# A change to a kernel

A Trainium2 kernel in Tile. Each change is traced through the code before it is run; then its result is given, and at the end why.

## The inputs

From the reference program:

~~~python
D_MODEL = 2048
BATCH = 1
SEQ = 256
DEPTH = 2
D_ATTN = D_MODEL
D_SSM = D_MODEL
D_MIX = D_ATTN + D_SSM
HEAD_DIM = 128
N_HEADS_ATTN = D_ATTN // HEAD_DIM
N_KV_GROUPS = 2
HEADS_PER_GROUP = N_HEADS_ATTN // N_KV_GROUPS
KV_WIDTH = N_KV_GROUPS * HEAD_DIM
CMP_BLOCK = 32
CMP_STRIDE = 16
CMP_RATIO = CMP_BLOCK // CMP_STRIDE
CMP_HIDDEN = 256
SLC_BLOCK = 64
N_SELECT = 16
WINDOW = 512
Q_BLOCK = 128
ROPE_THETA = 10000.0
NEG_INF = -1e30
SEL_FORCED = 1e4
SSM_HEAD_DIM = 64
N_HEADS_SSM = D_SSM // SSM_HEAD_DIM
N_SSM_GROUPS = 8
SSM_HEADS_PER_GROUP = N_HEADS_SSM // N_SSM_GROUPS
D_STATE = 128
CONV_WIDTH = 4
CONV_DIM = D_SSM + 2 * N_SSM_GROUPS * D_STATE
SSD_CHUNK = 256
PROJ_WIDTHS = (D_ATTN, KV_WIDTH, KV_WIDTH, KV_WIDTH, KV_WIDTH, KV_WIDTH, KV_WIDTH,
               3 * N_HEADS_ATTN, D_ATTN, CONV_DIM, N_HEADS_SSM, D_SSM)
D_PROJ = sum(PROJ_WIDTHS)
POS_OFFSET_MAX = 4096
kernel_name = "hymba_nsa_mamba2_hybrid"
_first_inputs = setup_inputs
~~~

The reference program's inputs, by name, type and shape:

~~~text
x: float32 [1, 256, 2048]
positions: int32 [1, 256]
norm_w: float32 [2, 2048]
w_in: float32 [2, 2048, 11856]
cmp_pe_k: float32 [2, 32, 128]
cmp_w1_k: float32 [2, 32, 128, 256]
cmp_w2_k: float32 [2, 256, 128]
cmp_pe_v: float32 [2, 32, 128]
cmp_w1_v: float32 [2, 32, 128, 256]
cmp_w2_v: float32 [2, 256, 128]
conv_w: float32 [2, 4, 4096]
conv_b: float32 [2, 4096]
dt_bias: float32 [2, 32]
a_log: float32 [2, 32]
d_skip: float32 [2, 32]
norm_attn_w: float32 [2, 2048]
norm_ssm_w: float32 [2, 2048]
w_out: float32 [2, 4096, 2048]
final_norm_w: float32 [2048]
~~~

## The kernel

This version passes the check below.

~~~python
from contextlib import ExitStack
import numpy as np
import concourse.bacc as bacc
import concourse.bass as bass
import concourse.tile as tile
from concourse import mybir
from concourse._compat import with_exitstack
from concourse.bass_utils import run_bass_kernel_spmd
F32 = mybir.dt.float32
F32R = mybir.dt.float32r
I32 = mybir.dt.int32
AF = mybir.ActivationFunctionType
OP = mybir.AluOpType
SEQ, DM, DEPTH = 256, 2048, 2
NK = DM // 128
EPS = 1e-6
NEG = -1e30
O_Q, O_KC, O_VC, O_KS, O_VS, O_KW, O_VW = 0, 2048, 2304, 2560, 2816, 3072, 3328
O_GATE, O_ZA, O_X, O_B, O_C, O_DT, O_ZS = 3584, 3632, 5680, 7728, 8752, 9776, 9808
P_NW, P_CW, P_CB, P_DS, P_NA, P_NS = 0, 16, 144, 176, 192, 208
P_PE, P_DTB, P_AL, P_FN, NP_ = 224, 288, 320, 352, 368
C_ID, C_MK, C_M2, C_CM, C_RV, C_I4, C_IF, C_SG, NC_ = 0, 128, 512, 768, 800, 801, 833, 834, 835
NF = 4
WARM = (1, 2, 1, 1, 1, 1, 1, 0)
WAITS = [1, 0, 0, 4, 0, 2, 0, 0, 0, 2, 0, 2, 0, 0, 0, 1, 1, 2, 0, 0, 0, 1, 1, 0, 3, 3, 2, 2, 0, 2, 1, 1, 2, 1, 0, 1, 1, 1, 1, 4, 3, 1, 1, 3, 4, 0, 1, 0, 0, 4, 4, 2, 2, 0, 1, 2, 0, 2, 2, 0, 1, 1, 1, 3]
EN = 3
ROPE, SINW = 37, 2
W1S, W1N, W1B = 8, 2, 4
def coltiles():
    t = [("gd", 0)]
    for g in range(8):
        t += [("C", g), ("B", g), ("x", 2 * g), ("x", 2 * g + 1), ("z", 2 * g), ("z", 2 * g + 1)]
    t += [("kc", 0), ("kc", 1), ("vc", 0), ("vc", 1)]
    t += [("q", 0), ("q", 1), ("ks", 0), ("kw", 0), ("ks", 1), ("kw", 1)]
    t += [("vs", 0), ("vw", 0), ("vs", 1), ("vw", 1)]
    for p in range(8):
        if p < 7:
            t += [("q", 2 * p + 2), ("q", 2 * p + 3)]
        t += [("za", 2 * p), ("za", 2 * p + 1)]
    return t
COL0 = {"C": O_C, "B": O_B, "x": O_X, "z": O_ZS, "kc": O_KC, "vc": O_VC, "ks": O_KS,
        "kw": O_KW, "vs": O_VS, "vw": O_VW, "q": O_Q, "za": O_ZA}
def items():
    out = []
    n = 0
    s = None
    tiles = coltiles()
    out += [("p",) + t + (hf,) for hf in range(2) for t in tiles[:NF]]
    for kind, i in tiles[NF:]:
        for hf in range(2):
            out.append(("p", kind, i, hf))
            if kind == "kc" and s is None:
                s = 0
            if s is not None:
                s += 1
                while n < 32 and s >= W1S and n < (s - W1S + W1N) // W1N * W1B:
                    out.append(("w", n // 16, n % 16))
                    n += 1
    tail = out[-4:]
    del out[-4:]
    for half in range(2):
        for d in range(NK):
            out += [("o", d, 2 - 2 * half, half), ("o", d, 3 - 2 * half, half)]
            if half == 0 and d == 1:
                out += tail
    return out
ITEMS = items()
WITEMS = [it for it in ITEMS if it[0] != "w"]
NS = len(WITEMS)
NW1 = 32
@with_exitstack
def body(ctx: ExitStack, tc: tile.TileContext, wst, w1, xin, pos, w2, par, con, y):
    nc = tc.nc
    ACT, DVE, PE, POOL = nc.scalar, nc.vector, nc.tensor, nc.gpsimd
    RS, RA = 5, 1
    FIRST = ((0, 256), (256, 512), (512, 1024))
    NR, NH, NL, LH, LL = 5, 4, 4, 2, 2
    pp = ctx.enter_context(tc.tile_pool(name="pp", bufs=1))
    qq = ctx.enter_context(tc.tile_pool(name="qq", bufs=1, space=bass.MemoryType.PSUM))
    dd = ctx.enter_context(tc.tile_pool(name="dd", bufs=1, space=bass.MemoryType.DRAM))
    ctx.enter_context(tc.manual_schedule())
    cnt = [0]
    def sb(shape, tag, dt=F32, bufs=1):
        cnt[0] += 1
        return pp.tile(shape, dt, tag=tag, name=f"{tag}_{cnt[0]}", bufs=bufs)
    def pst(tag, shape=(128, 512), bufs=1):
        cnt[0] += 1
        return qq.tile(list(shape), F32, tag=tag, name=f"p{tag}_{cnt[0]}", bufs=bufs)
    def W(k):
        for _ in range(WAITS[k]):
            yield
    table = [None]
    def act(out, in_, f=AF.Copy, **kw):
        if f in (AF.Ln, AF.Exp) and table[0] != AF.Exp:
            ACT.preload_act_table_set("natural_log_exp_and_others")
            table[0] = AF.Exp
        elif f in (AF.Silu, AF.Sin):
            table[0] = f
        ACT.activation(out, in_, f, **kw)
    def tt(out, a, b, op):
        DVE.tensor_tensor(out, a, b, op=op)
    def stt(out, a, s, b, op0, op1):
        DVE.scalar_tensor_tensor(out, a, s, b, op0=op0, op1=op1)
    def f(ap):
        return ap.bitcast(F32)
    def lo(out, full, hi):
        tt(out, full, f(hi), OP.subtract)
    def mm(out, lhsT, rhs, start, stop):
        PE.matmul(out, lhsT, rhs, start=start, stop=stop, skip_group_check=True)
    def mm3(out, ah, al, bh, bl, start, stop):
        mm(out, ah, bh, start, False)
        mm(out, ah, bl, False, False)
        mm(out, al, bh, False, stop)
    raw, hi_t, lo_t = {}, {}, {}
    state = {"dma": 0, "hi": 0, "lo": 0}
    def pump_dma():
        while state["dma"] < min(state["lo"] + NR, DEPTH * NS):
            d = state["dma"]
            raw[d] = sb([128, 1024], "wr", bufs=NR)
            nc.sync.dma_start(raw[d], wst[d])
            state["dma"] += 1
    def split(i, part=1024):
        while state["hi"] < min(i + LH + 1, DEPTH * NS):
            j = state["hi"]
            state["hi"] += 1
            hi_t[j] = sb([128, 1024], "wh", F32R, bufs=NH)
            for c in range(0, 1024, part):
                act(hi_t[j][:, c:c + part], raw[j][:, c:c + part])
        while state["lo"] < min(i + LL + 1, DEPTH * NS):
            j = state["lo"]
            state["lo"] += 1
            lo_t[j] = sb([128, 1024], "wl", F32R, bufs=NL)
            for c in range(0, 1024, part):
                lo(lo_t[j][:, c:c + part], raw[j][:, c:c + part], hi_t[j][:, c:c + part])
            pump_dma()
    xw = sb([128, NK + NK * SEQ], "xT")
    nw0 = xw[:, 0:NK]
    xT = xw[:, NK:].rearrange("p (a b) -> p a b", a=NK)
    cst = sb([128, NC_], "con")
    prm = sb([128, NP_], "par")
    attn = sb([128, NK, SEQ], "att")
    reg = attn.rearrange("p a b -> p (a b)")
    posi = sb([128, SEQ], "sin").bitcast(I32)
    def pump_one():
        d = state["dma"]
        raw[d] = sb([128, 1024], "wr", bufs=NR)
        nc.sync.dma_start(raw[d], wst[d])
        state["dma"] += 1
    def load_x(a, b):
        c = NK + SEQ * a if a else 0
        nc.sync.dma_start(xw[:, c:NK + SEQ * b], xin[:, c:NK + SEQ * b])
    raw[0] = sb([128, 1024], "wr", bufs=NR)
    state["dma"] = 1
    for a, b in FIRST:
        nc.scalar.dma_start(raw[0][:, a:b], wst[0][:, a:b])
    load_x(0, 1)
    load_x(1, 4)
    load_x(4, 8)
    pump_one()
    pump_one()
    load_x(8, 12)
    pump_one()
    load_x(12, 16)
    pump_one()
    nc.sync.dma_start(prm, par[0])
    nc.sync.dma_start(cst, con)
    pump_dma()
    ident = cst[:, C_ID:C_ID + 128]
    mk3 = cst[:, C_MK:C_MK + 384]
    ones = cst[:, C_MK + 128:C_MK + 256]
    tri = cst[:, C_MK:C_MK + 128]
    m2 = cst[:, C_M2:C_M2 + 256].rearrange("p (a b) -> p a b", a=2)
    cm = cst[:, C_CM:C_CM + 32].rearrange("p (a b) -> p a b", a=2)
    rv = cst[:, C_RV:C_RV + 1]
    i4 = cst[:, C_I4:C_I4 + 32]
    eps = sb([128, 1], "eps")
    DVE.memset(eps, EPS)
    ACT.preload_act_table_set("natural_log_exp_and_others")
    table[0] = AF.Exp
    sq = [None]
    cosT = sb([128, SEQ], "cos")
    sinT = [None]
    def rope_tables():
        for _ in range(ROPE):
            yield
        x, r = (sb([128, 512], "V", bufs=4) for _ in range(2))
        ang, n, r = x[:, 0:256], x[:, 256:512], r[:, 0:256]
        DVE.tensor_copy(ang, posi)
        sinT[0] = sn = sb([128, SEQ], "sin")
        yield
        DVE.tensor_scalar(ang, ang, cst[:, C_IF:C_IF + 1], None, op0=OP.mult)
        yield
        MG = 12582912.0
        DVE.tensor_scalar(n, ang, float(np.float32(1 / (2 * np.pi))), MG, op0=OP.mult, op1=OP.add)
        yield
        DVE.tensor_scalar(n, n, -MG, None, op0=OP.add)
        yield
        rest = 2 * np.pi
        parts = []
        for bits in (7, 12, 12, 24):
            e = np.floor(np.log2(abs(rest)))
            q = 2.0 ** (e - bits + 1)
            c = np.round(rest / q) * q if bits < 24 else float(np.float32(rest))
            parts.append(float(c))
            rest -= c
        src = ang
        for c in parts:
            stt(r, n, -c, src, OP.mult, OP.add)
            src = r
            yield
        PI = float(np.nextafter(np.float32(np.pi), np.float32(0)))
        DVE.tensor_scalar(r, r, PI, -PI, op0=OP.min, op1=OP.max)
        for _ in range(SINW):
            yield
        act(sn, r, AF.Sin)
        act(ang, r, AF.Sin, scale=0.5)
        yield
        tt(ang, ang, ang, OP.mult)
        yield
        DVE.tensor_scalar(cosT, ang, -2.0, 1.0, op0=OP.mult, op1=OP.add)
        yield
        DVE.tensor_scalar(sn, sn, cst[:, C_SG:C_SG + 1], None, op0=OP.mult)
    one = sb([128, 1], "one", F32R)
    onr = one.to_broadcast([128, 128])
    KT = [sb([128, 2, 2, 272], f"KT{g}", F32R) for g in range(2)]
    VC = [sb([96, 2, 128], f"VC{g}", F32R) for g in range(2)]
    PC = [None]
    for t in KT:
        POOL.memset(f(t[:, :, 0, 256:272]), 0.0)
    hd = sb([128, 2, 128], "hd")
    POOL.memset(hd, 0.0)
    hg = hd.rearrange("p b (g n) -> p b g n", g=2)
    cs = sb([128, 2, 32], "cs")
    dts = sb([128, 2, 32], "dts")
    gates = sb([128, 2, 48], "gates")
    def rms(srcs, n, v, y0, end=False, on=None, w=None):
        ps = pst("t", bufs=2)
        for j, a in enumerate(srcs):
            mm(ps[:, :256], ones if on is None else on, a, j == 0, j == len(srcs) - 1)
        yield from W(w[0]) if w else (None,)
        act(y0, ps[:, :256], AF.Ln, scale=1.0 / n, bias=eps)
        act(y0, y0, AF.Exp, scale=-0.5)
        if end:
            DVE.tensor_scalar(v, ps[:, :256], 1.0 / n, EPS, op0=OP.mult, op1=OP.add)
        else:
            act(v, ps[:, :256], AF.Identity, scale=1.0 / n, bias=eps)
        yield from W(w[1]) if w else (None,)
        stt(v, v, -0.5, y0, OP.mult, OP.mult)
        tt(v, v, y0, OP.mult)
        stt(v, v, 1.5, y0, OP.add, OP.mult)
    def sumsq(x_ap, first):
        if first:
            sq[0] = sb([128, 256], "SQ")
            act(sq[0], x_ap, AF.Square)
        else:
            t = sb([128, 256], "ev")
            act(t, x_ap, AF.Square)
            POOL.tensor_tensor(sq[0], sq[0], t, op=OP.add)
    sides = []
    pending = []
    def tick():
        for s in list(sides):
            try:
                next(s)
            except StopIteration:
                sides.remove(s)
    def after(fn):
        pending.append(fn)
    rr = [None]
    def rmul(dst):
        POOL.tensor_tensor(dst, dst, rr[0], op=OP.mult)
    def evac(ps, dst, mul=True):
        t = sb([128, 256], "ev")
        act(t, ps[:, 256:512])
        tt(dst, ps[:, :256], t, OP.add)
        if mul:
            rmul(dst)
    def scaled(src, wcol, dst):
        act(dst[:, :256], src, scale=wcol)
        stt(dst[:, 256:], src, wcol, f(dst[:, :256]), OP.mult, OP.subtract)
    def rope(u, c, s):
        n = u.shape[-1]
        t = sb([128, 256], "rt")
        t = t[:, :n] if len(u.shape) == 2 else t[:, :u.shape[1] * n].rearrange("p (a b) -> p a b", b=n)
        tt(t[0:64], u[64:128], s[64:128], OP.mult)
        tt(t[64:128], u[0:64], s[0:64], OP.mult)
        tt(u, u, c, OP.mult)
        tt(u, u, t, OP.add)
    wz = sb([128, 512], "za", F32R)
    DVE.memset(f(wz), 0.0)
    pz = pst("b2", (128, 1024))[:, 0:512]
    for _ in range(6):
        mm(pz, wz[:, 0:128], wz, True, True)
    h = [None] * NK
    def make_h(a, b):
        for k in range(a, b):
            h[k] = sb([128, 512], f"h{k}", F32R)
            scaled(xT[:, k], nw0[:, k:k + 1], h[k])
    state["hi"] = state["lo"] = 1
    hi_t[0] = sb([128, 1024], "wh", F32R, bufs=NH)
    lo_t[0] = sb([128, 1024], "wl", F32R, bufs=NL)
    for j, (a, b) in enumerate(FIRST):
        make_h((0, 1, 2)[j], (1, 2, 4)[j])
        act(hi_t[0][:, a:b], raw[0][:, a:b])
        lo(lo_t[0][:, a:b], raw[0][:, a:b], hi_t[0][:, a:b])
    make_h(4, 8)
    split(1 - LH)
    nc.gpsimd.dma_start(posi, bass.AP(tensor=pos.tensor, offset=pos.offset, ap=[[0, 128], [1, SEQ]]))
    xf = xT.rearrange("p a b -> p (a b)")
    def square(c):
        act(reg[:, c:c + 1024], xf[:, c:c + 1024], AF.Square)
    def first_slots(slot):
        if slot < 2:
            make_h(8 + 4 * slot, 12 + 4 * slot)
            square(1024 * slot)
        elif slot == 2:
            square(2048)
            tt(reg[:, 0:1024], reg[:, 0:1024], reg[:, 1024:2048], OP.add)
        elif slot == 3:
            square(3072)
            tt(reg[:, 0:1024], reg[:, 0:1024], reg[:, 2048:3072], OP.add)
        elif slot == 4:
            tt(reg[:, 0:1024], reg[:, 0:1024], reg[:, 3072:4096], OP.add)
            tt(reg[:, 0:512], reg[:, 0:512], reg[:, 512:1024], OP.add)
    sqs = [reg[:, 0:256], reg[:, 256:512]]
    for L in range(DEPTH):
        hn, sn = "hs"[L % 2], "sh"[L % 2]
        nxt = [None] * NK
        ms = [None] * NK
        V = [[None] * 2 for _ in range(2)]
        C = {}
        w1t = []
        def pump_w1(n):
            while len(w1t) < min(n, NW1):
                t = sb([128, 2, 256], "V", bufs=4)
                nc.sync.dma_start(t, w1[L * NW1 + len(w1t)])
                w1t.append(t)
        def gd_side(G):
            while not rr:
                yield
            rmul(G)
            if L == 0:
                act(one, ones[:, 0:1])
            yield from W(27)
            if L == 0:
                sides.append(rope_tables())
            yield from W(28)
            ps = pst("t", bufs=2).rearrange("p (a b) -> p a b", a=4)
            for b in range(2):
                PE.transpose(ps[:, b, :], G[:, b * 128:b * 128 + 128], ident)
            yield from W(29)
            x, e, z, q = (reg[:, 3584 + 64 * j:3648 + 64 * j].rearrange("p (a b) -> p a b", a=2) for j in range(4))
            ea = reg[:, 3840:3872]
            tt(x, ps[:, 0:2, 64:96], prm[:, None, P_DTB:P_DTB + 32].to_broadcast([128, 2, 32]), OP.add)
            act(gates, ps[:, 0:2, 0:48], AF.Exp, scale=-1.0)
            stt(e, x, -1.0, x, OP.mult, OP.max)
            yield from W(30)
            act(e, e, AF.Exp, scale=-1.0)
            act(ea, prm[:, P_AL:P_AL + 32], AF.Exp)
            yield from W(31)
            DVE.tensor_scalar(z, e, 2.0, None, op0=OP.add)
            DVE.reciprocal(z, z)
            tt(z, z, e, OP.mult)
            tt(e, z, z, OP.mult)
            DVE.tensor_scalar(q, e, 1.0 / 15, None, op0=OP.mult)
            yield from W(32)
            for k in (13, 11, 9, 7, 5, 3):
                stt(q, q, 1.0 / k, e, OP.add, OP.mult)
            yield from W(33)
            stt(q, q, 1.0, z, OP.add, OP.mult)
            DVE.tensor_scalar(q, q, 2.0, None, op0=OP.mult)
            stt(dts, x, 0.0, q, OP.max, OP.add)
            stt(z, dts, -1.0, ea[:, None, :].to_broadcast([128, 2, 32]), OP.mult, OP.mult)
            yield from W(34)
            yield from W(35)
            ps = pst("t", bufs=2)
            mm(ps[0:32, 0:256], z[:, 0, :], mk3[:, 0:256], True, False)
            mm(ps[0:32, 128:256], z[:, 1, :], tri, False, True)
            yield from W(36)
            cT = sb([128, 256], "rt")[0:32]
            act(cT, ps[0:32, :256])
            cum = C["cum"] = dd.tile([32, 256], F32, tag="cum", name=f"cum_{L}", bufs=2)
            nc.sync.dma_start(cum, cT)
            yield from W(37)
            ps = pst("t", bufs=2)
            for b in range(2):
                PE.transpose(ps[:, b * 32:b * 32 + 32], cT[:, b * 128:b * 128 + 128], ident[0:32, 0:32])
            yield from W(38)
            DVE.tensor_copy(cs, ps[:, 0:64].rearrange("p (a b) -> p a b", a=2))
            C["gd"] = 1
            yield from W(39)
            yield from W(40)
            DVE.tensor_scalar(gates, gates, 1.0, None, op0=OP.add)
            DVE.reciprocal(gates, gates)
            gv = gates.rearrange("p a (h b) -> p a h b", b=3)
            DVE.tensor_scalar(gv[:, 0, :, 0], gv[:, 0, :, 0], rv, None, op0=OP.mult)
        def conv_side(U, dst, ct):
            while not rr:
                yield
            rmul(U)
            yield from W(41)
            while C.get("conv") == slot:
                yield
            C["conv"] = slot
            w = prm[:, P_CW + 4 * ct:P_CW + 4 * ct + 4]
            act(dst, U, AF.Identity, scale=w[:, 3:4], bias=prm[:, P_CB + ct:P_CB + ct + 1])
            yield from W(42)
            for tap in (2, 1, 0):
                s = 3 - tap
                stt(dst[:, s:], U[:, :256 - s], w[:, tap:tap + 1], dst[:, s:], OP.mult, OP.add)
        def spread_side(g):
            while "cum" not in C:
                yield
            E = C["E", g] = sb([128, 1536], "B", bufs=2).rearrange("p (h l) -> p h l", h=4)
            cum = C["cum"]
            for to, a, b in ((0, 0, 256), (256, 128, 256)):
                src = bass.AP(tensor=cum.tensor, offset=cum.offset + 1024 * g + a,
                              ap=[[0, 128], [256, 4], [1, b - a]])
                nc.sync.dma_start(E[:, :, to:to + b - a], src)
        def ssm_side(g, CV):
            yield from W(0)
            act(CV, CV, AF.Silu)
            yield from W(1)
            while C.get("py", g - 1) < g - 1:
                yield
            bh = sb([128, 2, 256], "Q", F32R, bufs=2)
            act(bh, CV[:, 0:2])
            yield from W(2)
            bl = sb([128, 2, 256], "Q", F32R, bufs=2)
            POOL.tensor_tensor(bl, CV[:, 0:2], f(bh), op=OP.subtract)
            yield from W(3)
            cb = pst("b1")
            for c in (0, 128):
                mm3(cb[:, 2 * c:256 + c], bh[:, 1, c:c + 128], bl[:, 1, c:c + 128], bh[:, 0, c:], bl[:, 0, c:],
                    True, True)
            px = pst("t", bufs=2).rearrange("p (b c) -> p b c", b=2)
            for b in range(2):
                for c in range(2):
                    PE.transpose(px[:, b, c * 128:c * 128 + 128], CV[:, 2 + c, b * 128:b * 128 + 128], ident)
            yield from W(4)
            while "gd" not in C:
                yield
            E = C["E", g]
            cbm = reg[:, 1536:1920]
            tt(cbm, cb[:, :384], mk3, OP.mult)
            xdt = reg[:, 2048:2560].rearrange("p (b h c) -> p b h c", b=2, h=4)
            tt(xdt, px.rearrange("p b (h c) -> p b h c", h=4),
               dts[:, :, 4 * g:4 * g + 4, None].to_broadcast([128, 2, 4, 64]), OP.mult)
            yield from W(5)
            for hh in range(4):
                c = 4 * g + hh
                act(E[:, hh, 0:256], E[:, hh, 0:256], AF.Relu, scale=-1.0, bias=cs[:, 0, c:c + 1])
                act(E[:, hh, 256:384], E[:, hh, 256:384], AF.Relu, scale=-1.0, bias=cs[:, 1, c:c + 1])
                if hh < 3:
                    yield from W(6 + hh)
            yield from W(9)
            act(E, E, AF.Exp, scale=-1.0)
            yield from W(10)
            tt(E[:, 0:EN], E[:, 0:EN], cbm[:, None, :].to_broadcast([128, EN, 384]), OP.mult)
            for hh in range(EN, 4):
                POOL.tensor_tensor(E[:, hh], E[:, hh], cbm, op=OP.mult)
            yield from W(11)
            py = pst("o").rearrange("p (c l) -> p c l", c=2)
            for c in range(2):
                for j in range(2):
                    mm(py[64 * j:64 * j + 64, c], xdt[:, 0, 2 * c + j], E[:, 2 * c + j, 0:256], True, False)
                for j in range(2):
                    mm(py[64 * j:64 * j + 64, c, 128:256], xdt[:, 1, 2 * c + j], E[:, 2 * c + j, 256:384],
                       False, True)
            C["py"] = g
            yield from W(16)
            while C.get("a", g - 1) < g - 1:
                yield
            a = reg[:, 2560:3072].rearrange("p (c l) -> p c l", c=2)
            for c in range(2):
                stt(a[:, c], CV[:, 2 + c], prm[:, P_DS + 2 * g + c:P_DS + 2 * g + c + 1], py[:, c],
                    OP.mult, OP.add)
            tt(a, a, CV[:, 4:6], OP.mult)
            C["cv"] = g
            yield from W(17)
            s = reg[:, 3072:3584].rearrange("p (c l) -> p c l", c=2)
            act(s, a, AF.Square)
            yield from W(18)
            POOL.tensor_tensor(s[:, 0], s[:, 0], s[:, 1], op=OP.add)
            yield from W(19)
            for k in (2 * g, 2 * g + 1):
                ms[k] = sb([128, 512], f"{sn}{k}", F32R)
            sh, sl = ms[2 * g][:, 0:256], ms[2 * g][:, 256:512]
            act(sh, s[:, 0])
            yield from W(20)
            POOL.tensor_tensor(sl, s[:, 0], f(sh), op=OP.subtract)
            yield from W(21)
            m = reg[:, 3584:4096].rearrange("p (c l) -> p c l", c=2)
            r = s[:, 1]
            yield from rms([sh, sl], 256, r, m[:, 1], on=onr, w=(22, 23))
            yield from W(24)
            for c in range(2):
                k = 2 * g + c
                stt(m[:, c], a[:, c], prm[:, P_NS + k:P_NS + k + 1], r, OP.mult, OP.mult)
            yield from W(25)
            for c in range(2):
                k = 2 * g + c
                act(ms[k][:, :256], m[:, c])
            yield from W(26)
            for c in range(2):
                k = 2 * g + c
                lo(ms[k][:, 256:], m[:, c], ms[k][:, :256])
            C["a"] = g
        def build_U(u, g, kv):
            U = C["U", kv]
            pe = prm[:, P_PE + 32 * kv:P_PE + 32 * kv + 32]
            yield from W(43)
            DVE.tensor_copy(U[:, 16:32, g, 15], pe[:, 16:32])
            v = u.rearrange("p (c i) -> p i c", i=16)
            for r in range(2):
                n = 16 - r
                tt(U[:, r * 16:r * 16 + 16, g, 0:n], v[:, :, r:16],
                   pe[:, r * 16:r * 16 + 16, None].to_broadcast([128, 16, n]), OP.add)
        def cmp_side(kv, acc):
            s = sb([128, 256], "uu", bufs=3)
            act(s, acc[:, :256])
            yield from W(44)
            yield from W(45)
            ps = pst("t", bufs=2)
            for b in range(2):
                mm(ps[:, b * 32:b * 32 + 32], s[:, b * 128:b * 128 + 128], i4, True, True)
            yield from W(46)
            for c in (0, 48):
                act(hg[:, :, :, c:c + 16], ps[:, 0:64].rearrange("p (b g n) -> p b g n", b=2, g=2), AF.Silu)
            yield from W(47)
            yield from W(48)
            wc = C["w2"][:, 2 * kv:2 * kv + 2]
            ps = pst("t", bufs=2)
            if kv == 0:
                for b in range(2):
                    mm(ps[:, 0:32], wc[:, b], hg[:, b, :, 0:16], b == 0, b == 1)
                yield from W(49)
                u = C["U", 0][:, 0]
                act(u, ps[:, 0:32].rearrange("p (a b) -> p a b", a=2))
                bc = [t[:, None, 31::16].to_broadcast([128, 2, 15]) for t in (cosT, sinT[0])]
                rope(u[:, :, 0:15], bc[0], bc[1])
                yield from W(50)
                for g in range(2):
                    act(KT[g][:, 0, 0, 256:271], u[:, g, 0:15])
                    lo(KT[g][:, 1, 0, 256:271], u[:, g, 0:15], KT[g][:, 0, 0, 256:271])
                C["kcmp"] = 1
            else:
                for g in range(2):
                    for b in range(2):
                        mm(ps[0:64, 128 * g:128 * g + 128], hg[:, b, g], wc[:, b], b == 0, b == 1)
                yield from W(51)
                for g in range(2):
                    for t in range(2):
                        for r in (0, 32):
                            act(VC[g][r:r + 32, t], ps[32 * t:32 * t + 32, 128 * g:128 * g + 128])
                yield from W(52)
                for g in range(2):
                    for t in range(2):
                        lo(VC[g][64:96, t], ps[32 * t:32 * t + 32, 128 * g:128 * g + 128], VC[g][0:32, t])
                C["vcmp"] = 1
        def k_side(u, g, b):
            yield from W(53)
            rope(u, cosT, sinT[0])
            yield from W(54)
            u = u.rearrange("p (a b) -> p a b", a=2)
            c = slice(128 * b, 128 * b + 128)
            act(KT[g][:, 0, :, c], u)
            yield from W(55)
            lo(KT[g][:, 1, :, c], u, KT[g][:, 0, :, c])
            C["nk"] = C.get("nk", 0) + 1
        def v_side(u, g, b):
            yield from W(56)
            yield from W(57)
            V[g][b] = sb([128, 2, 2, 128], "V", F32R, bufs=4)
            ps = pst("t", bufs=2)
            for t in range(2):
                PE.transpose(ps[:, t * 128:t * 128 + 128], u[:, t * 128:t * 128 + 128], ident)
            yield from W(58)
            p3 = ps[:, 0:256].rearrange("p (a b) -> p a b", a=2)
            act(V[g][b][:, :, 0], p3)
            yield from W(59)
            lo(V[g][b][:, :, 1], p3, V[g][b][:, :, 0])
            C["nv"] = C.get("nv", 0) + 1
        def q_side(u, i):
            yield from W(60)
            while C["py"] < 7:
                yield
            Q = C["Q", i] = sb([128, 2, 256], "Q", F32R, bufs=2)
            rope(u, cosT, sinT[0])
            yield from W(61)
            act(Q[:, 0], u)
            yield from W(62)
            lo(Q[:, 1], u, Q[:, 0])
            if i % 2:
                sides.append(att_side(i // 2, (C["Q", i - 1], Q)))
        SC = -float(128 ** -0.5)
        def att_side(p, Q):
            g = p // 4
            kt = KT[g]
            while "w1v" not in C:
                yield
            A = sb([128, 1600], "A")
            S = A[:, 64:1600].rearrange("p (h c) -> p h c", h=2)
            Sc = A[:, 0:64].rearrange("p (h t n) -> p h t n", h=2, t=2)
            nm = sb([128, 2, 2, 3], "nm", bufs=2)
            sm = sb([128, 2, 2, 3], "sm", bufs=2)
            def scores(hh):
                s0 = pst("b1")
                for i, (a, b) in enumerate(((0, 0), (0, 1), (1, 0))):
                    mm(s0[:, :272], Q[hh][:, a, 0:128], kt[:, b, 0, :], i == 0, i == 2)
                s1 = pst("b2", (128, 1024))
                for i, (a, b) in enumerate(((0, 0), (0, 1), (1, 0))):
                    mm(s1[:, 0:272], Q[hh][:, a, 128:256], kt[:, b, 0, :], i == 0, i == 2)
                    mm(s1[:, 512:768], Q[hh][:, a, 128:256], kt[:, b, 1, 0:256], i == 0, i == 2)
                return s0, s1.rearrange("p (a b) -> p a b", a=2)
            def views(hh):
                s = S[:, hh]
                return [s[:, 0:128], s[:, 128:256], Sc[:, hh, 0],
                        s[:, 256:512].rearrange("p (a b) -> p a b", a=2),
                        s[:, 512:768].rearrange("p (a b) -> p a b", a=2), Sc[:, hh, 1]]
            def ttr(o, i, m, acc):
                DVE.tensor_tensor_reduce(out=o, in0=i, in1=m, op0=OP.add, op1=OP.min, scale=SC,
                                         scalar=3e38, accum_out=acc)
            def masked(hh, s0, s1):
                v = views(hh)
                ins = [(s0[:, 0:128], m2[:, 1]), (s0[:, 128:256], m2[:, 1]), (s0[:, 256:272], cm[:, 0]),
                       (s1[:, :, 0:128], m2), (s1[:, :, 128:256], m2), (s1[:, 0, 256:272], cm[:, 1])]
                for j, (i, m) in enumerate(ins):
                    ttr(v[j], i, m, nm[:, hh, j // 3, j % 3:j % 3 + 1])
            def expo(hh):
                v = views(hh)
                for j in range(6):
                    act(v[j], v[j], AF.Exp, scale=-1.0, bias=nm[:, hh, j // 3, j % 3:j % 3 + 1],
                        accum_out=sm[:, hh, j // 3, j % 3:j % 3 + 1])
            while "kcmp" not in C or C["nk"] < 4:
                yield
            s = scores(0)
            yield
            masked(0, *s)
            yield
            s = scores(1)
            expo(0)
            yield
            masked(1, *s)
            yield
            expo(1)
            yield
            DVE.reciprocal(sm, sm)
            gp = gates.rearrange("p a (h b) -> p h a b", b=3)[:, 2 * p:2 * p + 2]
            perm = (1, 2, 0)
            for j in range(3):
                tt(sm[:, :, :, j], sm[:, :, :, j], gp[:, :, :, perm[j]], OP.mult)
            w = S[:, :, 0:256].rearrange("p h (k c) -> p h k c", k=2)
            tt(w, w, sm[:, :, 0, 0:2, None].to_broadcast([128, 2, 2, 128]), OP.mult)
            for hh in range(2):
                for k in range(2):
                    w = S[:, hh, 256 + 256 * k:512 + 256 * k]
                    act(w, w, scale=sm[:, hh, 1, k:k + 1])
            tt(Sc, Sc, sm[:, :, :, 2:3].to_broadcast([128, 2, 2, 16]), OP.mult)
            yield
            while C.get("nv", 0) < 4 or "vcmp" not in C:
                yield
            PH = sb([128, 1536], "B", F32R, bufs=2)
            PL = sb([128, 1536], "B", F32R, bufs=2)
            pts = []
            for k in range(2):
                pt = pst("t", bufs=2)
                for hh in range(2):
                    PE.transpose(pt[:, hh * 256:hh * 256 + 128], S[:, hh, 128 * k:128 * k + 128], ident)
                    PE.transpose(pt[:, hh * 256 + 128:hh * 256 + 256],
                                 S[:, hh, 256 + 256 * k:384 + 256 * k], ident)
                pts.append(pt)
            yield
            for k in range(2):
                act(PH[:, 512 * k:512 * k + 512], pts[k])
            yield
            for k in range(2):
                c = slice(512 * k, 512 * k + 512)
                lo(PL[:, c], pts[k], PH[:, c])
            yield
            pt = pst("t", bufs=2)
            for k in range(2):
                for hh in range(2):
                    PE.transpose(pt[:, k * 256 + hh * 128:k * 256 + hh * 128 + 128],
                                 S[:, hh, 384 + 256 * k:512 + 256 * k], ident)
            pk = pst("t", bufs=2)
            PE.transpose(pk[0:64, 0:128], A[:, 0:64], ident)
            yield
            c = slice(1024, 1536)
            act(PH[:, c], pt)
            pcc = PC[0]
            for hh in range(2):
                for r in (0, 64):
                    act(pcc[r:r + 32, 128 * hh:128 * hh + 128], pk[32 * hh:32 * hh + 32, 0:128])
            yield
            lo(PL[:, c], pt, PH[:, c])
            for hh in range(2):
                q = slice(128 * hh, 128 * hh + 128)
                lo(pcc[32:64, q], pk[32 * hh:32 * hh + 32, 0:128], pcc[0:32, q])
            yield
            o = pst("o")
            for k in range(2):
                vv = V[g][k]
                c = slice(512 * k, 512 * k + 512)
                mm3(o, vv[:, 0, 0], vv[:, 0, 1], PH[:, c], PL[:, c], k == 0, False)
            o2 = o.rearrange("p (h q) -> p h q", h=2)
            for t in range(2):
                mm(o2[:, :, 128 * t:128 * t + 128], VC[g][:, t], pcc.rearrange("p (h q) -> p h q", h=2), False, False)
            o2 = o2[:, :, 128:256]
            for k in range(2):
                vv = V[g][k]
                c = slice(1024 + 256 * k, 1280 + 256 * k)
                hv = PH[:, c].rearrange("p (h q) -> p h q", h=2)
                lv = PL[:, c].rearrange("p (h q) -> p h q", h=2)
                mm3(o2, vv[:, 1, 0], vv[:, 1, 1], hv, lv, False, k == 1)
            yield
            a = reg[:, 512 * p:512 * p + 512]
            while ("zs", p) not in C:
                yield
            za = C["za", p]
            tt(a, o, za, OP.mult)
            POOL.tensor_tensor(za, a, a, op=OP.mult)
            if p == 0:
                sq[0] = sb([128, 256], "SQ")
                POOL.tensor_tensor(sq[0], za[:, 0:256], za[:, 256:512], op=OP.add)
            else:
                for j in range(2):
                    POOL.tensor_tensor(sq[0], sq[0], za[:, 256 * j:256 * j + 256], op=OP.add)
            if p == 7:
                yield
                r = sb([128, 256], "uu", bufs=3)
                yield from rms([sq[0]], DM, r, sb([128, 256], "uu", bufs=3))
                yield
                for k in range(NK + 2):
                    if k < NK:
                        stt(attn[:, k], attn[:, k], prm[:, P_NA + k:P_NA + k + 1], r, OP.mult, OP.mult)
                    if 0 < k <= NK:
                        ma[k - 1] = sb([128, 512], f"{hn}{k - 1}", F32R)
                        act(ma[k - 1][:, :256], attn[:, k - 1])
                    if k > 1:
                        lo(ma[k - 2][:, 256:], attn[:, k - 2], ma[k - 2][:, :256])
                    yield
                if L + 1 < DEPTH:
                    C["prm"] = sb([128, NP_], "par")
                    nc.gpsimd.dma_start(C["prm"], par[L + 1])
        ma = [None] * NK
        def on_coltile(kind, i, ps):
            if kind == "gd":
                G = sb([128, 512], "za")[:, 0:256]
                evac(ps, G, False)
                sides.append(gd_side(G))
            elif kind in ("C", "B", "x"):
                g = i // 2 if kind == "x" else i
                if kind == "x":
                    assert C.get("cv", -1) >= g - 2
                if kind == "C":
                    if g % 2:
                        t = reg[:, 0:1536]
                    else:
                        if g == 0:
                            C["A"] = sb([128, 1600], "A")
                        t = C["A"][:, 0:1536]
                    C["CV"] = t.rearrange("p (a b) -> p a b", a=6)
                U = sb([128, 256], "uu", bufs=3)
                evac(ps, U, False)
                ct = {"C": 24 + i, "B": 16 + i, "x": i}[kind]
                s = {"C": 0, "B": 1, "x": 2 + i % 2}[kind]
                sides.append(conv_side(U, C["CV"][:, s], ct))
            elif kind == "z":
                evac(ps, C["CV"][:, 4 + i % 2])
                if i % 2:
                    sides.append(ssm_side(i // 2, C["CV"]))
                else:
                    sides.append(spread_side(i // 2))
            elif kind in ("kc", "vc"):
                if i == 0 and kind == "kc":
                    C["w2"] = sb([128, 4, 128], "za")
                    nc.gpsimd.dma_start(C["w2"], w2[L])
                    pump_w1(4)
                    for j, X in ((1, sb([128, 1600], "A")), (0, sb([128, 1536], "B", bufs=2))):
                        C["U", j] = X[:, 0:1024].rearrange("p (r g n) -> p r g n", r=32, g=2)
                u = sb([128, 256], "uu", bufs=3)
                evac(ps, u)
                sides.append(build_U(u, i, int(kind == "vc")))
            elif kind in ("ks", "kw", "vs", "vw"):
                u = sb([128, 256], "uu", bufs=3)
                evac(ps, u)
                sides.append((k_side if kind[0] == "k" else v_side)(u, i, int(kind[1] == "w")))
            elif kind == "q":
                if i == 0:
                    PC[0] = sb([96, 256], "PC", F32R)
                u = sb([128, 256], "uu", bufs=3)
                evac(ps, u)
                sides.append(q_side(u, i))
            elif kind == "za":
                if i % 2 == 0:
                    C["za", i // 2] = sb([128, 512], "za")
                z = C["za", i // 2]
                evac(ps, z[:, 256 * (i % 2):256 * (i % 2) + 256])
                if i % 2:
                    def zs(z=z, p=i // 2):
                        yield from W(63)
                        act(z, z, AF.Silu)
                        C["zs", p] = 1
                    sides.append(zs())
        slot = -1
        acc_of = {}
        for it in ITEMS:
            if it[0] == "w":
                kv, j = it[1], it[2]
                if j == 0:
                    C["acc"] = pst("b2", (128, 1024)) if kv == 0 else pst("o")
                acc = C["acc"]
                U = C["U", kv].rearrange("p r g n -> p r (g n)")
                rw = w1t[16 * kv + j]
                for m in range(2):
                    q = 2 * (j % 2) + m
                    mm(acc[32 * q:32 * q + 32, 0:256], U[:, 2 * j + m], rw[:, m], j < 2, j > 13)
                pump_w1(16 * kv + j + 5)
                if j == 15:
                    sides.append(cmp_side(kv, acc))
                    if kv:
                        C["w1v"] = 1
                continue
            slot += 1
            i = L * NS + slot
            if it[0] == "p":
                first, last = it[3] == 0, it[3] == 1
                src = h[8 * it[3]:8 * it[3] + 8]
            else:
                d, kq = it[1:3]
                first, last = kq % 2 == 0, kq % 2 == 1
                src = ms[8 * kq - 16:8 * kq - 8] if kq >= 2 else ma[8 * kq:8 * kq + 8]
            if first:
                acc_of[it[1:3] if it[0] == "p" else d] = (
                    pst("o") if slot == 1 else pst("b1") if slot == 3 else pst("pj", bufs=2))
            ps = acc_of[it[1:3] if it[0] == "p" else d]
            wh = hi_t[i].rearrange("p (k c) -> p k c", k=8)
            wl = lo_t[i].rearrange("p (k c) -> p k c", k=8)
            final = i == DEPTH * NS - 1
            n = 8 if final else 2 if it[0] == "p" and (L or slot) else 1
            for a in range(0, 8, n):
                for k in range(a, a + n):
                    mm(ps, wh[:, k], src[k], first and k == 0, False)
                for k in range(a, a + n):
                    mm(ps[:, 0:256], wl[:, k], src[k][:, 0:256], False, last and k == 7)
                if L == 0 and slot == 0:
                    for _ in range(WARM[a]):
                        mm(pz, wz[:, 0:128], wz, True, True)
            if slot == 3:
                for fn in pending:
                    fn()
                pending[:] = []
            split(i)
            if slot == 0:
                rr[:] = []
                rt_ = sb([128, 256], "rr")
                rgen = rms(sqs, DM, rt_, sb([128, 256], "uu", bufs=3))
            if L == 0:
                first_slots(slot)
            if slot == (0 if L else RS):
                next(rgen)
            if slot == (1 if L else RS + RA):
                next(rgen)
            if slot == (1 if L else RS + RA + 1):
                for _ in rgen:
                    pass
                rr.append(rt_)
            todo, pending[:] = list(pending), []
            for fn in todo:
                fn()
            tick()
            if last:
                if it[0] == "p":
                    after(lambda kind=it[1], j=it[2], ps=ps: on_coltile(kind, j, ps))
                else:
                    def fin(d=it[1], half=it[3], ps=ps):
                        tt(xT[:, d], xT[:, d], ps[:, 256:512], OP.add)
                        tt(xT[:, d], xT[:, d], ps[:, 0:256], OP.add)
                        if not half:
                            return
                        if d < NK - 1:
                            sumsq(xT[:, d], d == 0)
                        else:
                            t = sb([128, 256], "ev")
                            act(t, xT[:, d], AF.Square)
                            C["sqs"] = [sq[0], t]
                        if L + 1 < DEPTH:
                            nxt[d] = sb([128, 512], f"{sn}{d}", F32R)
                            scaled(xT[:, d], C["prm"][:, P_NW + d:P_NW + d + 1], nxt[d])
                        else:
                            act(xT[:, d], xT[:, d], scale=prm[:, P_FN + d:P_FN + d + 1])
                    after(fin)
        for fn in pending:
            fn()
        pending[:] = []
        while sides:
            tick()
        h, sqs = nxt, C["sqs"]
        if L + 1 < DEPTH:
            prm = C["prm"]
    r = sb([128, 256], "rr")
    for _ in rms(sqs, DM, r, sb([128, 256], "uu", bufs=3), True):
        pass
    for c, n in ((0, 1), (1, 1), (2, 2), (4, 2), (6, 2), (8, 2), (10, 2), (12, 2), (14, 2)):
        eng = POOL if c in (4, 10) else DVE
        x2 = xT[:, c:c + n]
        eng.tensor_tensor(x2, x2, r[:, None, :].to_broadcast([128, n, 256]), op=OP.mult)
        nc.sync.dma_start(y[:, c:c + n], x2)
def constants():
    c = np.zeros((128, NC_), np.float32)
    i = np.arange(128)
    tri = (i[:, None] <= i[None, :]).astype(np.float32)
    c[:, C_ID:C_ID + 128] = np.eye(128)
    c[:, C_MK:C_MK + 128] = tri
    c[:, C_MK + 128:C_MK + 256] = 1.0
    c[:, C_MK + 256:C_MK + 384] = tri
    c[:, C_M2 + 128:C_M2 + 256] = np.where(i[None, :] <= i[:, None], 0.0, NEG)
    for b in range(2):
        t = i + 128 * b
        n = np.arange(16)
        ok = (16 * n[None, :] + 31 <= t[:, None]) & (n[None, :] < 15)
        c[:, C_CM + 16 * b:C_CM + 16 * b + 16] = np.where(ok, 0.0, NEG)
    c[:, C_RV] = i >= 31
    for r in range(128):
        c[r, C_I4 + r % 32] = 1.0
    c[:, C_IF] = np.tile((10000.0 ** (-np.arange(64, dtype=np.float64) / 64)).astype(np.float32), 2)
    c[:, C_SG] = np.where(i < 64, 1.0, -1.0)
    return c
def pack_weights(w_in, w_out):
    out = np.empty((DEPTH * NS, 128, 1024), np.float32)
    for l in range(DEPTH):
        wi = w_in[l].reshape(2, 8, 128, -1)
        wo = w_out[l].reshape(4, 8, 128, -1)
        for n, it in enumerate(WITEMS):
            d3 = out[l * NS + n].reshape(128, 8, 128)
            if it[0] == "p":
                kind, i, hf = it[1:]
                if kind == "gd":
                    d3[:] = 0.0
                    d3[:, :, 0:48] = wi[hf][:, :, O_GATE:O_GATE + 48].transpose(1, 0, 2)
                    d3[:, :, 64:96] = wi[hf][:, :, O_DT:O_DT + 32].transpose(1, 0, 2)
                else:
                    c = COL0[kind] + 128 * i
                    d3[:] = wi[hf][:, :, c:c + 128].transpose(1, 0, 2)
            else:
                d, kq = it[1], it[2]
                d3[:] = wo[kq][:, :, 128 * d:128 * d + 128].transpose(1, 0, 2)
    return out
def pack_w1(w1k, w1v):
    w = np.stack([w1k, w1v], 1).reshape(DEPTH * NW1, 2, 128, 256)
    return np.ascontiguousarray(w.transpose(0, 2, 1, 3))
def cols(v):
    return v.reshape(-1, 128).T
def pack_params(norm_w, pe_k, pe_v, conv_w, conv_b, dt_bias, a_log, d_skip,
                norm_attn_w, norm_ssm_w, final_norm_w):
    p = np.zeros((DEPTH, 128, NP_), np.float32)
    for l in range(DEPTH):
        q = p[l]
        q[:, P_NW:P_NW + 16] = cols(norm_w[l])
        q[:, P_CW:P_CW + 128] = conv_w[l].reshape(4, 32, 128).transpose(2, 1, 0).reshape(128, 128)
        q[:, P_CB:P_CB + 32] = cols(conv_b[l])
        q[:, P_DS:P_DS + 16] = cols(np.repeat(d_skip[l], 64))
        q[:, P_NA:P_NA + 16] = cols(norm_attn_w[l])
        q[:, P_NS:P_NS + 16] = cols(norm_ssm_w[l])
        q[:, P_PE:P_PE + 32] = pe_k[l].T
        q[:, P_PE + 32:P_PE + 64] = pe_v[l].T
        q[:, P_DTB:P_DTB + 32] = dt_bias[l][None, :]
        q[:, P_AL:P_AL + 32] = a_log[l][None, :]
        q[:, P_FN:P_FN + 16] = cols(final_norm_w)
    return p
def layout(x, positions, norm_w, w_in, cmp_pe_k, cmp_w1_k, cmp_w2_k, cmp_pe_v, cmp_w1_v, cmp_w2_v,
           conv_w, conv_b, dt_bias, a_log, d_skip, norm_attn_w, norm_ssm_w, w_out, final_norm_w):
    A = lambda v: np.asarray(v)
    return [
        pack_weights(A(w_in), A(w_out)),
        pack_w1(A(cmp_w1_k), A(cmp_w1_v)),
        np.ascontiguousarray(np.concatenate([
            cols(A(norm_w)[0]), A(x)[0].T.reshape(NK, 128, SEQ).transpose(1, 0, 2).reshape(128, NK * SEQ)], 1)),
        np.ascontiguousarray(A(positions)[0]),
        np.ascontiguousarray(np.stack([A(cmp_w2_k), A(cmp_w2_v)], 1).reshape(DEPTH, 4, 128, 128).transpose(0, 2, 1, 3)),
        pack_params(A(norm_w), A(cmp_pe_k), A(cmp_pe_v), A(conv_w), A(conv_b),
                    A(dt_bias), A(a_log), A(d_skip), A(norm_attn_w), A(norm_ssm_w), A(final_norm_w)),
        constants(),
    ]
_NAMES = ("wst", "w1", "xin", "pos", "w2", "par", "con")
def kernel(**inputs):
    arrays = layout(**inputs)
    nc = bacc.Bacc("TRN2", target_bir_lowering=False, num_devices=1)
    aps = [nc.dram_tensor(n, a.shape, mybir.dt.from_np(a.dtype), kind="ExternalInput").ap()
           for n, a in zip(_NAMES, arrays)]
    y = nc.dram_tensor("y", (128, NK, SEQ), F32, kind="ExternalOutput").ap()
    with tile.TileContext(nc) as tc:
        body(tc, *aps, y)
    if not nc.is_finalized():
        nc.finalize()
    r = run_bass_kernel_spmd(nc, [dict(zip(_NAMES, arrays))], core_ids=[0])
    out = np.asarray(r.results[0]["y"])
    return np.ascontiguousarray(out.transpose(2, 1, 0).reshape(1, SEQ, DM))
~~~

## The check

Each version is built for the chip and then run in the instruction-level simulator with its race detector on. The run must end, and the outputs must be finite and agree with the reference within bounds. A version can fail by a data race, a semaphore race, a deadlock, NaN or inf, wrong values, a read of memory that it has not written, or a refusal by the build. The simulator fills memory that was never written with NaN and refuses most reads of bytes that still belong to an earlier tile. Tile gives a tile its slot at its first write; tiles of one tag take their slots in the order in which the code first writes them, while other ready work may be reordered; a deadlock over slots is found when the kernel is built. The race detector takes semaphore waits and drains, with what follows from them, as order. Queue order serves between TensorE's matmuls and transposes, except in the row-tile case below; on another engine it does not order a compute instruction's write after an earlier compute instruction's read, whatever the distance. It also counts as data races, when nothing orders them, two engines on one PSUM bank and 32-partition quadrant, reads included; two matmuls from different row tiles of one tiling mode into one bank and quadrant; and two Pool instructions in which different Q7 cores both read or both write the same 16 partitions, the cores being counted from each operand's start partition. A wait on an engine's compute instruction covers its earlier compute instructions. Most reads of SBUF or PSUM bytes last written under another tensor's name are refused, padding included.

## Change 1, to the kernel above

~~~diff
--- before.py
+++ after.py
@@ -21,7 +21,7 @@
 P_PE, P_DTB, P_AL, P_FN, NP_ = 224, 288, 320, 352, 368
 C_ID, C_MK, C_M2, C_CM, C_RV, C_I4, C_IF, C_SG, NC_ = 0, 128, 512, 768, 800, 801, 833, 834, 835
 NF = 4
-WARM = (1, 2, 1, 1, 1, 1, 1, 0)
+WARM = (2, 1, 0, 1, 2, 1, 0, 0)
 WAITS = [1, 0, 0, 4, 0, 2, 0, 0, 0, 2, 0, 2, 0, 0, 0, 1, 1, 2, 0, 0, 0, 1, 1, 0, 3, 3, 2, 2, 0, 2, 1, 1, 2, 1, 0, 1, 1, 1, 1, 4, 3, 1, 1, 3, 4, 0, 1, 0, 0, 4, 4, 2, 2, 0, 1, 2, 0, 2, 2, 0, 1, 1, 1, 3]
 EN = 3
 ROPE, SINW = 37, 2
@@ -72,8 +72,8 @@
 def body(ctx: ExitStack, tc: tile.TileContext, wst, w1, xin, pos, w2, par, con, y):
     nc = tc.nc
     ACT, DVE, PE, POOL = nc.scalar, nc.vector, nc.tensor, nc.gpsimd
-    RS, RA = 5, 1
-    FIRST = ((0, 256), (256, 512), (512, 1024))
+    RS, RA = 6, 1
+    FIRST = ((0, 256, 0, 1), (256, 512, 1, 3), (512, 1024, 3, 5))
     NR, NH, NL, LH, LL = 5, 4, 4, 2, 2
     pp = ctx.enter_context(tc.tile_pool(name="pp", bufs=1))
     qq = ctx.enter_context(tc.tile_pool(name="qq", bufs=1, space=bass.MemoryType.PSUM))
@@ -151,11 +151,15 @@
         nc.sync.dma_start(xw[:, c:NK + SEQ * b], xin[:, c:NK + SEQ * b])
     raw[0] = sb([128, 1024], "wr", bufs=NR)
     state["dma"] = 1
-    for a, b in FIRST:
-        nc.scalar.dma_start(raw[0][:, a:b], wst[0][:, a:b])
+    def load_w(a, b, eng):
+        eng.dma_start(raw[0][:, a:b], wst[0][:, a:b])
     load_x(0, 1)
-    load_x(1, 4)
-    load_x(4, 8)
+    load_w(0, 256, nc.scalar)
+    load_x(1, 3)
+    load_w(256, 512, nc.sync)
+    load_x(3, 5)
+    load_w(512, 1024, nc.sync)
+    load_x(5, 8)
     pump_one()
     pump_one()
     load_x(8, 12)
@@ -289,7 +293,7 @@
     wz = sb([128, 512], "za", F32R)
     DVE.memset(f(wz), 0.0)
     pz = pst("b2", (128, 1024))[:, 0:512]
-    for _ in range(6):
+    for _ in range(7):
         mm(pz, wz[:, 0:128], wz, True, True)
     h = [None] * NK
     def make_h(a, b):
@@ -299,27 +303,28 @@
     state["hi"] = state["lo"] = 1
     hi_t[0] = sb([128, 1024], "wh", F32R, bufs=NH)
     lo_t[0] = sb([128, 1024], "wl", F32R, bufs=NL)
-    for j, (a, b) in enumerate(FIRST):
-        make_h((0, 1, 2)[j], (1, 2, 4)[j])
+    for a, b, k0, k1 in FIRST:
+        make_h(k0, k1)
         act(hi_t[0][:, a:b], raw[0][:, a:b])
         lo(lo_t[0][:, a:b], raw[0][:, a:b], hi_t[0][:, a:b])
-    make_h(4, 8)
-    split(1 - LH)
-    nc.gpsimd.dma_start(posi, bass.AP(tensor=pos.tensor, offset=pos.offset, ap=[[0, 128], [1, SEQ]]))
+    make_h(5, 8)
+    split(1 - LH, 512)
     xf = xT.rearrange("p a b -> p (a b)")
     def square(c):
         act(reg[:, c:c + 1024], xf[:, c:c + 1024], AF.Square)
     def first_slots(slot):
-        if slot < 2:
-            make_h(8 + 4 * slot, 12 + 4 * slot)
-            square(1024 * slot)
-        elif slot == 2:
+        if slot in (1, 2):
+            make_h(4 + 4 * slot, 8 + 4 * slot)
+        elif slot == 3:
+            nc.gpsimd.dma_start(posi, bass.AP(tensor=pos.tensor, offset=pos.offset, ap=[[0, 128], [1, SEQ]]))
+            square(0)
+            square(1024)
+        elif slot == 4:
+            tt(reg[:, 0:1024], reg[:, 0:1024], reg[:, 1024:2048], OP.add)
             square(2048)
-            tt(reg[:, 0:1024], reg[:, 0:1024], reg[:, 1024:2048], OP.add)
-        elif slot == 3:
             square(3072)
+        elif slot == 5:
             tt(reg[:, 0:1024], reg[:, 0:1024], reg[:, 2048:3072], OP.add)
-        elif slot == 4:
             tt(reg[:, 0:1024], reg[:, 0:1024], reg[:, 3072:4096], OP.add)
             tt(reg[:, 0:512], reg[:, 0:512], reg[:, 512:1024], OP.add)
     sqs = [reg[:, 0:256], reg[:, 256:512]]
~~~

### Trace

**Step 1. The diff, hunk by hunk.**
- `WARM` changes from `(1, 2, 1, 1, 1, 1, 1, 0)` to `(2, 1, 0, 1, 2, 1, 0, 0)`. It sets the number of dummy matmuls into `pz` (tag `b2`) in slot 0.
- `RS` goes 5 → 6, which moves the three `rgen` steps of layer 0 and so the `rr.append`. `FIRST` now carries x-tile ranges.
- The loads of `raw[0]` are split over the scalar and sync queues. The x loads become 0:1, 1:3, 3:5, 5:8.
- The warm loop goes 6 → 7.
- The first `make_h`/split loop uses new ranges, then `make_h(5, 8)` and `split(1 - LH, 512)`. The `posi` DMA moves.
- `first_slots` moves `make_h(8..16)` to slots 1 and 2, the squares to slots 3 and 4, and the last adds to slot 5.

**Step 2. The warm matmuls.** `WARM` is read as `WARM[a]` with a = 0..7, since n = 1 in layer 0, slot 0, and eight entries are present. Each dummy is `mm(pz, wz[:, 0:128], wz, True, True)`, all on TensorE, and `pz` is never read. Matmuls start and complete in program order. Nothing else opens `b2` before `kc`.

**Step 3. Are all columns of `raw[0]` and `xw` loaded before use?** The `load_w` ranges 0:256, 256:512 and 512:1024 cover 1024 columns without overlap. `load_x(0, 1)` covers the 16 norm columns plus tile 0, followed by 1:3, 3:5, 5:8, 8:12 and 12:16. All 16 tiles are covered. The reads go through the same tiles `raw[0]` and `xw`, so Tile's tracked dependencies supply the completion waits.

**Step 4. Is every `h[k]` written before its matmul?** The loop makes 0, 1–2 and 3–4, and `make_h(5, 8)` makes 5–7. Slot 0 needs `h[0:8]`. Slots 0–3 are half 0 of `gd, C0, B0, x0`, and slots 4–7 are half 1. `h[8:16]` is first sliced at slot 4. `make_h(8, 12)` runs in slot 1 and `make_h(12, 16)` in slot 2. No `None` is reached.

**Step 5. The squares.** Slot 3 writes reg 0:1024 and 1024:2048. Slot 4 adds the second into the first and writes 2048:4096. Slot 5 adds 2048:3072 and 3072:4096, then folds 512:1024 into 0:512. The first `next(rgen)` is now slot 6 and reads `sqs` = reg 0:512. The sum is complete. `gd_side` uses reg 3584 and up only after `rr` plus two ticks, later than slot 5.

**Step 6. `posi`.** The DMA is issued in slot 3. The read, `DVE.tensor_copy(ang, posi)`, sits behind `gd_side` and 37 ticks of `ROPE`. The same `sin` tile is written first, and `sinT[0]` follows the copy.

**Step 7. `split(1 - LH, 512)`.** Here i = -1, so `hi` and `lo` run to 2 and create tile 1 in two pieces each. Both loops cover 0:1024.

**Step 8. The later `rr` and the tag `uu` (bufs=3).** The order within one slot is: matmuls, `split`, `first_slots`, `next(rgen)`, the pending `on_coltile`, then `tick()`. A coltile whose last half is slot s is evacuated in slot s+1.
- Slot 6: `next(rgen)` issues only the matmuls. `on_coltile("C")` then writes U_C, the first `uu` tile.
- Slot 7: the second `next(rgen)` writes y0, then U_B is written. All three slots are taken.
- Slot 8: `rgen` finishes with y0's last read, and `rr.append(rt_)` follows. U_x0 is then written.

Does slot 8 already jam? Allocation is from a free pool, and y0's last access precedes U_x0's write, so y0's slot can serve. At slot 8 the live tiles are U_C, U_B and U_x0, exactly three.

**Step 9. When is U_C released?** `conv_side` stops at `while not rr`. `WAITS[41]` and `WAITS[42]` are both 1, counting ten per row (entries 40–49 are 3, 1, 1, 3, 4, 0, 1, 0, 0, 4).
- Tick 8: `rmul(U_C)`, then one yield.
- Tick 9: `C["conv"] = 9`, `act(dst, U, ...)`, one yield. The B and x0 sides see `C.get("conv") == slot` and yield.
- Tick 10: the three `stt(dst[:, s:], U[:, :256 - s], ...)`, the last reads of U_C.

U_B gets its `act` no earlier than tick 10, and U_x0 is later still.

**Step 10. The next `uu` tile.** x1 is `tiles[4]`, in slots 8 and 9, so its `on_coltile` runs in slot 10, before tick 10. It does `U = sb([128, 256], "uu", bufs=3)`, then `evac`, whose first write of U is `tt(dst, ps[:, :256], t, OP.add)` on DVE. At that point U_C, U_B and U_x0 all still have readers later in the code. The fourth tile needs U_C's release, and U_C's last readers are DVE `stt` instructions issued behind this `tt`. In code order on VectorE, the `tt` waits on a release that only instructions behind it can give.

**Step 11. Was this closed before the change?** With RS = 5, `rr` was appended in slot 7. U_C had `rmul` at tick 7, `act` at tick 8 and `stt` at tick 9, so its slot was free at slot 10, leaving U_B and U_x0 live. The margin was exactly one tick, and the new `RS` takes it.

**Step 12. Can reordering save it?** The `stt` on U_C does not depend on x1, so a scheduler free to hoist it would escape. The body runs under `tc.manual_schedule()` with hand-set `WAITS`, which reads as issue in code order. The internals of that mode are not printed. Elsewhere `uu` stays within three in code order: with kc/vc, a tile written at t is last read at t+3, and the third one after it comes at t+6. Layer 1 appends `rr` in slot 1, before any U exists.

**Step 13. Weighing.** The loads, h tiles, squares and `posi` all close. The one fault is a fourth live `uu` tile at slot 10 of layer 0, needed on DVE ahead of the instructions that free a slot. In code order it is certain, and it would be found at build as a slot deadlock. The remaining doubt is whether the scheduler may lift the `stt` group ahead.

Verdict before the run: it deadlocks (chance of passing: 20 in 100).

### Result

The version deadlocked.

~~~text
DeadlockException: Deadlock detected!
Tile uu_97_480 (needed by I-483, InstTensorTensor from kernel.py::101) is waiting for a slot of tag 'uu' of pool 'pp' (bufs=3); all of that tag's slots are held by uu_77_366, uu_82_395, uu_88_425.
Tile wr_102_512 (needed by I-513, InstDMACopy from kernel.py::120) is waiting for a slot of tag 'wr' of pool 'pp' (bufs=5); all of that tag's slots are held by wr_74_360, wr_81_390, wr_87_420, wr_92_454, wr_96_478.
Tile ppj_103_518 (needed by I-519, InstMatmult from kernel.py::109) is waiting for a slot of tag 'pj' of pool 'qq' (bufs=2); all of that tag's slots are held by ppj_84_399, ppj_93_457.
Tile ev_107_541 (needed by I-542, InstActivation from kernel.py::99) is waiting for a slot of tag 'ev' of pool 'pp' (bufs=1); all of that tag's slots are held by ev_98_481.
If the tiles on a line above must be live at the same time, raise bufs= for their tag or give some of them another tag.
  line 998, in kernel: with tile.TileContext(nc) as tc:
~~~

## Trying a fix

Steps 8 to 10 found this: `uu_97_480` is x1's `U`, and `uu_77_366`, `uu_82_395`, `uu_88_425` are those of C0, B0 and x0. `rr` must again arrive in slot 7. `RA` = 0 supplies that and keeps the new `RS` = 6.

~~~diff
--- before.py
+++ after.py
@@ -73,5 +73,5 @@
     nc = tc.nc
     ACT, DVE, PE, POOL = nc.scalar, nc.vector, nc.tensor, nc.gpsimd
-    RS, RA = 6, 1
+    RS, RA = 6, 0
     FIRST = ((0, 256, 0, 1), (256, 512, 1, 3), (512, 1024, 3, 5))
     NR, NH, NL, LH, LL = 5, 4, 4, 2, 2
~~~

Slot 6 now issues the rms matmuls and writes y0 before C0's `U`; slot 7 finishes and appends `rr`. C0's last reads fall in tick 9, so x1 in slot 10 finds a free `uu` slot, as before the change. The sums end in slot 5, before `sqs` is read. The matmuls and their evacuation now share a slot, where tracked dependencies order them. What remains is a second fault hidden in the moved loads or squares. Chance of passing: 93 in 100.

The patched version passed the check.

The run confirms that the patched version builds and passes; it was not run on a chip. The patch cures the fault for the check: `rr` arrives in slot 7, and `RS` = 6 stays. It gives up the slot of matmuls between the rms matmuls and their evacuation in layer 0. A fourth `uu` buffer is another place, if SBUF has room. The hunks were not tested one by one.

## Why change 1 failed

The rule, from the message: a tile waits for a slot until a holder of its tag's `bufs` is released, and a release comes only after the holder's last use. When the code writes the new tile before those uses on the same engine, and that engine's instructions keep their code order, the wait cannot end. Before the change, `RS, RA = 5, 1` appended `rr` in slot 7, so C0's reads ended at tick 9, ahead of x1's tile in slot 10.

On a chip. The build stops while the instructions are being ordered, so no program exists and nothing reaches a chip.

The trace in hindsight. The verdict before the run was right, by the right cause. Steps 8 to 10 decided it. Step 5 says `gd_side` uses reg 3584 and up after "`rr` plus two ticks". `WAITS[27]`, `WAITS[28]` and `WAITS[29]` are 2, 0 and 2, so it is four ticks; the conclusion stands. Step 12 left open whether `tc.manual_schedule()` could lift the `stt` group; the deadlock settles that it did not here. The patched version passed with `rr` back in slot 7, which bears the count out.

To carry over. When a change delays the event that waiting generators need, recount for every tag they hold the tick of each last read against the slot in which the next tile of that tag is first written, including which comes first within one slot.
